# A change to a kernel

A Trainium2 kernel in raw Bass. Each change is traced through the code before it is run; then its result is given, and at the end why.

## The inputs

From the reference program:

~~~python
D_MODEL = 2048
BATCH = 1
SEQ = 256
DEPTH = 1
N_DIFF_HEADS = 8
DIFF_QK_DIM = 64
DIFF_V_DIM = 2 * DIFF_QK_DIM
N_DSA_HEADS = 8
DSA_HEAD_DIM = 128
N_IDX_HEADS = 16
IDX_DIM = 64
INDEX_TOPK = 256
D_FF = ((8 * D_MODEL // 3 + 255) // 256) * 256
ROPE_THETA = 500000.0
ROPE_FRACTION = 4
Q_BLOCK = 128
ADA_CHUNKS = 6
RMS_EPS = 1e-6
DIFF_Q = N_DIFF_HEADS * 2 * DIFF_QK_DIM
DIFF_K = N_DIFF_HEADS * 2 * DIFF_QK_DIM
DIFF_V = N_DIFF_HEADS * DIFF_V_DIM
DSA_Q = N_DSA_HEADS * DSA_HEAD_DIM
DSA_K = DSA_HEAD_DIM
DSA_V = DSA_HEAD_DIM
IDX_Q = N_IDX_HEADS * IDX_DIM
IDX_K = IDX_DIM
IDX_W = N_IDX_HEADS
PROJ_SIZES = (DIFF_Q, DIFF_K, DIFF_V, DSA_Q, DSA_K, DSA_V, IDX_Q, IDX_K, IDX_W)
PROJ_TOTAL = sum(PROJ_SIZES)
MIX_WIDTH = DIFF_V + N_DSA_HEADS * DSA_HEAD_DIM
GRID_W = 64
N_META = 16
EPS = 1e-6
NEG_INF = -1e30
NA_HEADS = 8
NA_HEAD_DIM = 128
NA_WIN_ROWS = 8
NA_WIN_COLS = 16
NA_COL_BLOCK = 16
NA_KEY_COLS = NA_COL_BLOCK + NA_WIN_COLS
MLA_HEADS = 8
MLA_Q_RANK = 512
def setup_inputs(seed=0):
    out = dict(first_inputs(seed))
    for name, value in second_inputs(seed + 1).items():
        if name != "x":
            out[name + "_2"] = value
    return out
def setup_inputs(seed=0):
    import zlib
    import numpy as np
    out = dict(_drawn_inputs(seed))
    spreads = {}
    factors = {'g_ffn_post': 3.429,
     'lambda_q1': 8.0,
     'na_q_g_2': 3.783,
     'na_k_g_2': 3.006,
     'na_meta_bias_2': 11.905,
     'mla_cq_g_2': 4.405,
     'mla_q_g_2': 4.319,
     'mla_k_g_2': 4.763,
     'conv_b_2': 30.433,
     'na_rpb_2': 5.655,
     'na_out_g_2': 2.758,
     'mla_out_g_2': 2.79,
     'ffn_norm_g_2': 4.083}
    for name, (base, spread) in spreads.items():
        noise = np.random.default_rng([zlib.crc32(name.encode()), seed]).standard_normal(out[name].shape)
        drawn = base * np.exp(spread * noise) if base else spread * noise
        out[name] = __import__('jax').numpy.asarray(drawn.astype(out[name].dtype))
    for name, factor in factors.items():
        out[name] = (out[name] * factor).astype(out[name].dtype)
    return out
~~~

## The kernel

This version passes the check below. Parts that the changes do not touch are left out, as marked.

~~~python
from contextlib import ExitStack
import math
import numpy as np
import concourse.bass as bass
from concourse import mybir
from concourse.alu_op_type import AluOpType as ALU
F32 = mybir.dt.float32
F32R = mybir.dt.float32r
I32 = mybir.dt.int32
ACT = mybir.ActivationFunctionType
AX = mybir.AxisListType.X
P = 128
D = 2048
KT = D // P
S = 256
META = 16
N2 = S + META
NC = S + 2
FF = 5632
FT = FF // P
COLS = 512
# ... lines 22 to 44 left out
V_BADA, V_C, V_GAPRE = 0, 96, 112
# ... lines 46 to 60 left out
def constants():
# ... lines 62 to 92 left out
    positions = np.concatenate([META + np.arange(S), [META - 1], np.arange(META - 1)]).astype(np.float32)
# ... lines 94 to 118 left out
def in2_width(i):
    return (PROJ2 - 7 * COLS if ORDER_IN2[i] == 7 else COLS) if i < 8 else 384
# ... lines 121 to 133 left out
    def __init__(self, at=0):
        self.at, self.i, self.per = at, None, 0
# ... lines 136 to 139 left out
        self.at, self.i = self.start + self.per * times, None
# ... lines 141 to 149 left out
        for ins in links:
# ... lines 151 to 153 left out
def program(nc, a):
    with ExitStack() as ctx:
# ... lines 156 to 158 left out
        def place(name, shape, dt=F32, at=None):
            size = 4 * int(np.prod(shape[1:]))
            if at is None:
                at, cursor[0] = cursor[0], (cursor[0] + size + 31) // 32 * 32
            return nc.alloc_sbuf_tensor_at(name, shape, dt, offset=at)
# ... lines 164 to 178 left out
        xmeta = place("xmeta", [META, D], at=x_lo_at)
# ... lines 180 to 204 left out
        mbias = place("mbias", [P, 8, META + 1])
# ... lines 206 to 209 left out
        gpad = place("gpad", [P, 4, NC])
# ... lines 211 to 216 left out
        (turned_m, rows_m), _ = over(acc_at, ("turned_m", [META, 2, P]), ("rows_m", [P, 2, P]))
        turned_k = place("turned_k", [P, 2, 2, P], at=gpad_at)
        mrow_na = place("mrow_na", [P, 2, META], at=gain_at)
        mrow_mla = place("mrow_mla", [P, 2, N2], at=x_lo_at + 4 * 14 * N2)
        assert cursor[0] <= 229344, cursor[0]
        (proj, rope1, posf, causal, vtok, score, relu, selbias, ikk, dout, sheets, turned), end = over(
# ... lines 223 to 225 left out
        assert end <= arena_end, end - arena_end
        vtok_at, sheets_at = arena + 4 * (43 * S + 6 * S + S + 3 * P), end - 12288
        assert vtok_at + 8 * D <= end - 12288 - 4 * 8 * S
# ... lines 229 to 233 left out
        xtok = place("xtok", [P, 2, D], at=vtok_at)
        (packs, lam_in, pos_i), _ = over(sheets_at, ("packs", [P, 4, P]), ("lam_in", [P, 4, 64]),
                                         ("pos_i", [P, S], I32))
        norm_row = place("norm_row", [P, S], at=end - 4 * 2 * 3 * P)
        staged = [place(f"staged{i}", [P, UK * COLS], at=(x_hi_at if i < 4 else arena) + 8192 * (i % 4))
                  for i in range(8)]
        (branch_a, branch_a_ssq), _ = over(arena, ("branch_a", [P, KT, S]),
                                           ("branch_a_ssq", [P, 2, S]))
        branch_f_ssq = place("branch_f_ssq", [P, 2, S], at=x_lo_at + 4 * D)
        res2_ssq = place("res2_ssq", [P, 2, NC], at=arena)
        (proj2, vtok2, sheets2, turned2, na_out, mla_out), end = over(
            arena, ("proj2", [P, 43, N2]), ("vtok2", [P, 3, 8, P]), ("sheets2", [P, 3, 2, N2]),
            ("turned2", [P, 2, 3 * S]), ("na_out", [P, 8, NC]), ("mla_out", [P, 8, NC]))
        assert end <= arena_end, end - arena_end
        sq_wide = place("sq_wide", [P, 7, N2], at=end - 4 * 8 * NC)
        stat2 = place("stat2", [16, 2, N2], at=end - 4 * 2 * 8 * NC - 4 * 2 * 3 * S)
        na_out_ssq = place("na_out_ssq", [P, 2, NC], at=x_hi_at + 4 * 14 * N2)
        mla_out_ssq = place("mla_out_ssq", [P, 2, NC], at=x_hi_at + 4 * 14 * N2)
        rq, rq_neg, rq_meta, rq_meta_neg = iwt[:, :, 0:8], iwt[:, :, 8:16], top8[:, 0:2], top8[:, 2:4]
        bias_na = place("bias_na", [P, 8, 6, 64], at=arena + T2_FREE * N2 * 4)
        bias_raw = place("bias_raw", [P, 8, 6, 64], at=arena + 43 * N2 * 4)
        (rope_s2, rope_c2), _ = over(arena + 43 * N2 * 4 + 12288, ("rope_s2", [64, 2, N2]),
                                     ("rope_c2", [64, 2, N2]))
        out_tok = place("out_tok", [P, 2, COLS], at=arena)
        bank = [ctx.enter_context(nc.psum_tensor(f"bank{i}", [P, COLS], F32)) for i in range(8)]
        ident = cst[:, C_ID:C_ID + P]
        raw_loaded = [sem(f"raw_loaded{i}") for i in range(RAW)]
        raw_free = [sem(f"raw_free{i}") for i in range(RAW)]
        staged_in = [sem(f"staged_in{i}") for i in range(8)]
        staged_used = sem("staged_used")
        x_summed = sem("x_summed")
# ... lines 265 to 275 left out
        meta_in, bias_in, mb_in, pos2_in = sem("meta_in"), sem("bias_in"), sem("meta_bias_in"), sem("pos2_in")
        cleared, packs_turned, vec_ready, csilu_ready = (sem("cleared"), sem("packs_turned"), sem("vec_ready"),
# ... lines 278 to 305 left out
        bias_turned, bias_ready, kpe_ready = sem("bias_turned"), sem("bias_ready"), sem("kpe_ready")
# ... lines 307 to 314 left out
        norms, at = {}, dict(sq=0, col=0, presum=0, norm=0, group=0, use=0, split=0)
        def norm(name, n, dim, groups, uses, split=False, presum=None, given=None, shared=None, direct=0,
                 column=False):
            norms[name] = dict(n=n, dim=dim, groups=groups, uses=uses, split=split, presum=presum, given=given,
                               shared=shared, direct=direct, column=column or presum is not None or given is not None,
                               first=dict(at))
            tiles = 0 if given is not None else sum(len(g) for g in groups) + (shared is not None)
# ... lines 322 to 325 left out
            at["group"] += len(groups) if uses else 0
            at["use"] += len(uses)
            at["split"] += len(uses) if split else 0
        def g_col(v, rows=P):
            return vec[0:rows, v:v + 1]
        def one(rows=P):
            return cst[0:rows, C_ONE:C_ONE + 1]
        qn = lambda h: proj2[:, 2 * h, :]
        qr = lambda h: proj2[0:64, 2 * h + 1, :]
        kn = lambda h: proj2[:, 16 + h, :]
        vv = lambda h: proj2[:, T2_FREE + h, :]
        kr = lambda h: proj2[0:64, T2_FREE + h, :]
        kpe = proj2[0:64, T2_KPE, :]
        kpg = proj2[0:64, T2_CQ, :]
# ... lines 340 to 356 left out
        for part, first_tile in (("na_q0", 0), ("na_q1", 4), ("na_k0", 8), ("na_k1", 12)):
            norm(part, N2, P, [[proj2[:, first_tile + t, :]] for t in range(4)],
                 [(t, proj2[:, first_tile + t, :], g_col(V_NAQ if first_tile < 8 else V_NAK),
                   proj2[:, first_tile + t, :]) for t in range(4)])
        latents = [proj2[:, T2_CQ + t, :] for t in range(6)]
        norm("latent", N2, 512, [latents[0:4], latents[4:6] * 2],
             [(t // 4, latents[t], g_col(V_CQG + t if t < 4 else V_CKVG + t - 4), latents[t]) for t in range(6)])
        norm("na_out", NC, 1024, [[na_out[:, t, :] for t in range(8)]],
             [(0, na_out[:, t, :], g_col(V_NAOUT + t), x_hi[:, t, 0:NC], x_lo[:, t, 0:NC], None)
# ... lines 366 to 369 left out
        norm("mla_out", NC, 1024, [[mla_out[:, t, :] for t in range(8)]],
             [(0, mla_out[:, t, :], g_col(V_MLAOUT + t), x_hi[:, 8 + t, 0:NC], x_lo[:, 8 + t, 0:NC], None)
              for t in range(8)], True, mla_out_ssq, direct=1)
        norm("ffn2", NC, D, [[x_res[:, t, 0:NC] for t in range(KT)]],
             [(0, x_res[:, t, 0:NC], g_col(V_FFN + t), x_hi[:, t, 0:NC], x_lo[:, t, 0:NC], None)
# ... lines 375 to 381 left out
        def square_ring(name):
            return sq if name == "diff" else sq_wide if norms[name]["n"] == N2 and name != "mix" else sq4
# ... lines 384 to 391 left out
        def spread_row(name, g, rows, n):
# ... lines 393 to 398 left out
            return bank[5 if len(norms[name]["groups"]) == 1 else 7 - g % 4][0:rows, 0:n]
        def norm_end(name, what):
            n = norms[name]
            return n["first"][what] + {"norm": 1, "group": len(n["groups"]), "use": len(n["uses"]),
                                       "split": len(n["uses"]), "col": 1 if n["presum"] is not None else
                                       sum(len(g) for g in n["groups"]) + (n["shared"] is not None)}[what]
# ... lines 405 to 421 left out
        def rope_at(buf, r, src):
            rows, width = src.shape[0], int(np.prod(src.shape[1:]))
# ... lines 424 to 426 left out
            return buf[0:rows, r % 2, 0:width]
        K16 = [(4 * q, 4) for q in range(4)]
        K_O = K16[2:] + K16[:2]
        K44 = [(4 * q, 4) for q in range(8)] + [(32 + 3 * q, 3) for q in range(4)]
        FOUR = [P] * 4
        TAIL1 = [P, P, PROJ1 - 42 * P]
        TAIL2 = [P, P, PROJ2 - 30 * P]
# ... lines 434 to 452 left out
        def _(sp):
# ... lines 454 to 478 left out
            load(*unit("w_in", K16[0], ORDER_IN1[0] * COLS, in1_width(0)))
            u.at = 0
            bias = a["na_meta_bias_2"][0]
            def small_loads(part, n):
# ... lines 483 to 490 left out
                elif part == 2 and n == 2:
                    sp.dma_start(mbias[:, :, 1:META + 1], bias.unsqueeze(0).broadcast_to([P, 8, META])).then_inc(
                        mb_in, 16)
            for part in range(4):
                for n, j in enumerate(ORDER_IN1):
# ... lines 496 to 498 left out
                    if part or n:
                        load(*unit("w_in", K16[part], j * COLS, in1_width(n)))
# ... lines 501 to 513 left out
            out1(3, unit("w_gate", K16[0], 0))
            def mlp(gate, up, i, ahead, ada_block=None):
                for q in range(1, 4):
                    if ada_block is not None:
                        ada(q - 1, ada_block * COLS)
                    load(*unit(gate, K16[q], i * COLS))
                if ada_block is not None:
                    ada(3, ada_block * COLS)
                for q in range(4):
                    load(*unit(up, K16[q], i * COLS))
# ... lines 524 to 529 left out
            def plain(w, c0, ncol, ahead):
                for q in range(1, 4):
                    load(*unit(w, K16[q], c0, ncol))
                load(*ahead)
            mlp("w_gate", "w_up", 0, unit("w_gate", K16[0], COLS))
            loop(4, 12, lambda i: mlp("w_gate", "w_up", i + 1, unit("w_gate", K16[0], (i + 2) * COLS), i + ADA_MLP1))
            loop(5, 8, lambda i: mlp("w_gate", "w_up", i + 5, unit("w_gate", K16[0], (i + 6) * COLS)))
            mlp("w_gate", "w_up", 10, unit("w_down", K44[0], 0))
            loop(3, 12, lambda i: down("w_down", i, unit("w_down", K44[0], (i + 1) * COLS)))
            down("w_down", 3, unit("w_in_2", K16[0], 0))
# ... lines 540 to 546 left out
            for i, j in enumerate(ORDER_IN2):
                plain("w_in_2", j * COLS, in2_width(i), unit("w_in_2", K16[0], ORDER_IN2[i + 1] * COLS, in2_width(i + 1))
# ... lines 549 to 553 left out
            for half in range(2):
                for i in range(4):
                    for q in range(2):
                        load(*unit("w_out_2", K16[2 * half + q], i * COLS))
            load(*unit("w_gate_2", K16[0], 0))
            loop(10, 8, lambda i: mlp("w_gate_2", "w_up_2", i, unit("w_gate_2", K16[0], (i + 1) * COLS)))
# ... lines 560 to 563 left out
        def _(pool):
            for b in (packs, newton, rstd):
                pool.memset(b[:], 1.0).then_inc(cleared, 1)
# ... lines 567 to 617 left out
            pool.memset(rows_x[:, :], 0.0).then_inc(cleared, 1)
            pool.wait_ge(cleared, 4)
# ... lines 620 to 653 left out
                        ins = pool.tensor_scalar(diag[:, s, j, :], ident, inv, None, ALU.mult)
                    else:
                        ins = pool.tensor_scalar(diag[:, s, j, :], ident, inv, lamv[:, 5:6], ALU.mult, ALU.mult)
                ins.then_inc(h_normed, 1)
            for g in range(16):
                diagonals(g)
            pool.wait_ge(tile_done, 4 + 4 * BLOCKS_IN1 + 1)
            presum_start("attn_post")
            presum_blocks("attn_post", branch_a, BLOCKS_IN1)
            add_branch("attn_post", branch_a, 0)
            hidden_lows(0)
            pool.wait_ge(tile_done, 4 + 4 * (BLOCKS_OUT1 + 22))
# ... lines 666 to 671 stand in the diff
                pool.wait_ge(lat_high, k + 1)
                pool.tensor_tensor(x_lo[:, 8 + k, :], latents[k], x_hi[:, 8 + k, :], ALU.subtract).then_inc(lat_low, 1)
            def presum_heads(name, out, g0, meta):
                presum_start(name)
                pool.wait_ge(m_taken, meta)
                for h in range(7):
                    pool.wait_ge(h_taken, g0 + h + 1)
                    presum(name, out[:, h, :])
            pool.wait_ge(tile_done, 4 + 4 * BLOCKS_IN2)
            presum_heads("na_out", na_out, 16, 2)
            def key_ready():
                pool.wait_ge(kpe_ready, 1)
                pool.wait_ge(rope_ready, 6)
            rotate_cos("key", key_ready)
# ... lines 686 to 692 left out
            pool.memset(gpad[:, :, S + 1:S + 2], 0.0).then_inc(cleared, 1)
# ... lines 694 to 698 left out
        def _(act):
            d, su, t, ad, ur = Count(), Count(), Count(4), Count(), Count()
            def split(width=UK * COLS, skip=0, used=0, tiles=None):
# ... lines 702 to 708 left out
                act.activation(w_hi[ps][:, 0:width], raw[slot][:, 0:width], ACT.Copy).then_inc(hi_ready, 1)
# ... lines 710 to 713 left out
            def split_block(units, skip=0, width=UK * COLS, behind=UK * COLS, before=None):
                for j in range(1, units + 1):
                    if before:
                        before(j)
                    w = width if units < 12 or j < 8 else 3 * COLS
                    split(w if j < units else behind, skip(j) if callable(skip) else skip, used=j - 1, tiles=0 if j == 1 else None)
                su.at += units - 1
            def take(m, fn, inc=1, b=None):
                act.wait_ge(tile_done, t.value(m + 1))
                fn(bank[m] if b is None else b).then_inc(bank_freed, inc)
# ... lines 724 to 732 left out
            act.wait_ge(cleared, 1)
# ... lines 734 to 745 left out
            for g in range(KT // 2):
                act.wait_ge(x_turned, g + 1)
                act.activation(x_res[:, 2 * g:2 * g + 2, 0:S], bank[g % 2][:, :].rearrange(
                    "p (t n) -> p t n", t=2), ACT.Copy).then_inc(x_copied, 1)
            def take_row(s):
# ... lines 751 to 755 left out
                act.activation(ada_acc[:, :], ada_bank(s)[:, :], ACT.Copy).then_inc(ada_rows, 1)
            def take_columns(s):
                act.wait_ge(ada_cols, s + 1)
                act.activation(mod[:, 4 * ADA_ORDER[s]:4 * ADA_ORDER[s] + 4], bank[7][:, 0:4],
                               ACT.Copy).then_inc(ada_copied, 1)
            def take_ada(sums=bank[4][:, 0:4]):
                act.wait_ge(ada_cols, ad.value(1))
                act.activation(mod[:, bass.ds(ad.value() * 4, 4)], sums, ACT.Copy).then_inc(ada_copied, 1)
# ... lines 764 to 774 left out
            def square_into(name, j, src):
                n, ring = norms[name], square_ring(name)
# ... lines 777 to 781 left out
            def squares(name, after=None, part=None):
# ... lines 783 to 785 left out
                for g, group in enumerate(n["groups"] + shared):
# ... lines 787 to 814 left out
            def rope_rows(n):
# ... lines 816 to 818 left out
                if n == 3:
                    act.wait_ge(cleared, 4)
# ... lines 821 to 839 left out
            for u in range(44):
# ... lines 841 to 852 left out
                if part == 0:
                    tail = in1_width(n) < COLS
                    for m, rows in enumerate(TAIL1 if tail else FOUR):
                        take(m, lambda b: act.activation(proj[0:rows, 4 * ORDER_IN1[n] + m, :], b[0:rows, 0:S],
                                                         ACT.Copy), 2 if tail and m == 2 else 1, in1_bank(u, m))
# ... lines 858 to 892 left out
            def copy_turned(g):
# ... lines 894 to 899 left out
                if g < 16:
                    act.activation(turned[:, s, 0:3 * P], bank[4 * s + 2][:, 0:3 * P], ACT.Copy).then_inc(h_copied, 1)
                else:
                    act.activation(turned2[:, s, 0:COLS], bank[4 * s + 2][:, :], ACT.Copy)
                    act.activation(turned2[0:META, s, COLS:COLS + S], bank[4 * s + 3][0:META, 0:S],
                                   ACT.Copy).then_inc(h_copied, 1)
            def take_out(g):
# ... lines 907 to 911 left out
                act.activation(dst, src, ACT.Copy).then_inc(h_taken, 1)
# ... lines 913 to 947 left out
            def take_branch(branch, i, m, ssq):
# ... lines 949 to 951 left out
                take(m, lambda b: act.activation(branch[:, bass.ds(i * 4 + m, 1), :].rearrange(
                    "p a n -> p (a n)"), b[:, 0:S], ACT.Copy))
# ... lines 954 to 970 left out
            def mlp1(i, before=None, with_ada=False):
                split_block(4, skip=1 if with_ada else 0, before=before)
                for m in range(4):
                    act.wait_ge(hid_low, i * 4 + m + 1)
                    take(m, lambda b: act.activation(gpad[:, m, 0:S], b[:, 0:S], ACT.Silu))
# ... lines 976 to 979 left out
                for m in range(4):
                    act.wait_ge(up_freed, 4 + i * 4 + m + 1)
                    act.activation(hid_hi[:, bass.ds(i * 4 + m, 1), :].rearrange("p a n -> p (a n)"),
                                   gpad[:, m, 0:S], ACT.Copy).then_inc(hid_high, 1)
# ... lines 984 to 988 left out
            act.dma_start(xmeta[0:1, :], a["meta_tokens_2"][META - 1:META, :]).then_inc(meta_in, 16)
            act.dma_start(xmeta[1:META, :], a["meta_tokens_2"][0:META - 1, :]).then_inc(meta_in, 16)
# ... lines 991 to 996 left out
            for g in range(KT // 8):
                act.wait_ge(x_turned, 8 + g + 1)
                act.activation(x_res[:, 8 * g:8 * g + 8, S:N2], bank[5 + g % 2][:, 0:8 * META].rearrange(
                    "p (t n) -> p t n", t=8), ACT.Copy).then_inc(x_copied, 1)
# ... lines 1001 to 1014 left out
            def meta_turned(q):
                act.wait_ge(m_turned, q + 1)
                if q == 1:
                    act.activation(turned_k[:, :, :, :].rearrange("p r k h -> p (r k h)"), bank[6][:, :], ACT.Copy)
                act.activation(turned_m[:, :, :].rearrange("p r h -> p (r h)"), bank[7][0:META, 0:2 * P],
                               ACT.Copy).then_inc(m_copied, 1)
# ... lines 1021 to 1030 left out
            for i, j in enumerate(ORDER_IN2):
                for q in range(1, 5):
                    if i == 0:
                        highs("mix", 4 * q - 4, 4 * q)
                    split(UK * in2_width(i if q < 4 else i + 1), used=q - 1, tiles=0 if q == 1 else None)
                    if q == 2 and 1 <= i < 7:
                        in2_squares(i, ("na_q0", "na_q1", "na_k0", "na_k1", "latent", "latent")[i - 1],
                                    i - 5 if i >= 5 else None)
                    if i == 5 and q == 3:
                        sines(4, [rope2[:, k, :] for k in range(2)])
                su.at += 3
                if i == 7:
# ... lines 1043 to 1049 stand in the diff
                    act.wait_ge(n_lo, norm_end("mix", "split"))
                    act.dma_start(tmp[0:64, 1, :], a["positions_2"][0:1, :].broadcast_to([64, N2])).then_inc(pos2_in, 16)
            def latents_high():
                for k in range(6):
                    act.wait_ge(n_app, norms["latent"]["first"]["use"] + k + 1)
                    act.activation(x_hi[:, 8 + k, :], latents[k], ACT.Copy).then_inc(lat_high, 1)
            heads(16, 24, latents_high)
            def take_queries(j):
                for m in range(4):
                    rows = 64 if m % 2 else P
                    act.wait_ge(tile_done, t.value(m + 1))
                    square_into("mla_q", 4 * j + m, bank[m][0:rows, 0:N2])
                    act.activation(proj2[0:rows, 4 * j + m, :], bank[m][0:rows, 0:N2], ACT.Identity,
# ... lines 1063 to 1070 left out
            for j in range(4):
                if j % 2 == 0:
                    split(tiles=0)
                for m in range(4):
                    h = 2 * j + m // 2
                    take(m, lambda b: act.activation(vv(h) if m % 2 else kn(h), b[:, 0:N2], ACT.Copy))
# ... lines 1077 to 1096 left out
            for m in range(4):
                act.wait_ge(bank_freed, 4 + 4 * (FREED_NA + 3) + m + 1)
                square_into("ffn2", m, x_res[:, 12 + m, 0:NC])
            def mlp2(i, before=None):
                split_block(4, before=before)
                for m in range(4):
                    act.wait_ge(hid_low, (i + 11) * 4 + m + 1)
                    act.wait_ge(tile_done, t.value(m + 1))
                    act.activation(gpad[:, m, 0:1], bank[m][:, S:S + 1], ACT.Copy)
                    act.activation(gpad[:, m, 1:S + 1], bank[m][:, 0:S], ACT.Copy).then_inc(bank_freed, 1)
# ... lines 1107 to 1114 left out
                for m in range(4):
                    act.wait_ge(up_freed, 4 + (i + 11) * 4 + m + 1)
                    act.activation(hid_hi[:, bass.ds(i * 4 + m, 1), :].rearrange("p a n -> p (a n)"),
                                   gpad[:, m, 0:S], ACT.Copy).then_inc(hid_high, 1)
# ... lines 1119 to 1127 left out
            for q in range(8):
# ... lines 1129 to 1131 left out
                act.activation(out_tok[:, q % 2, :], bank[4 + q % 2][:, :], ACT.Copy).then_inc(y_copied, 1)
# ... lines 1133 to 1138 left out
        def _(dve):
            d, ur = Count(), Count()
            chain = Chain(dve, dve_chain)
            def rest(width=UK * COLS):
                slot, ps = ur.at % RAW, d.at % SPLIT
                dve.wait_ge(hi_ready, d.value(1))
                dve.tensor_tensor(w_lo[ps][:, 0:width], raw[slot][:, 0:width], w_hi[ps][:, 0:width],
# ... lines 1146 to 1192 left out
            def modulate_quarter(part):
# ... lines 1194 to 1196 left out
                chain(dve.tensor_tensor(both, both, bias, ALU.add))
                at_ = V_GAPRE + 4 * part
                chain(dve.scalar_tensor_tensor(gain[:, 0, 4 * part:4 * part + 4],
                                               mod[:, SC_A + 4 * part:SC_A + 4 * part + 4], 1.0, vec[:, at_:at_ + 4],
                                               ALU.add, ALU.mult))
            def statistics(name, half=None):
                n = norms[name]
                steps = {None: (0, 1, 2, 3), 0: (0, 1), 1: (2, 3)}[half] if half in (None, 0, 1) else half
                first, cols, groups = n["first"], n["n"], len(n["groups"])
                if n["given"] is not None:
                    v, h, y = newton[:, 0, 0:2], newton[:, 1, 0:2], rstd[:, 0:2]
                elif n["column"]:
                    k = len(blocks(cols))
                    v, h, y = newton[:, 0, 0:k], newton[:, 1, 0:k], rstd[:, 0:k]
                else:
                    v, h = (x[0:groups, 0:cols] for x in ((stat2[:, 0, :], stat2[:, 1, :]) if square_ring(name) is sq_wide
                                                          else (tmp[:, 0, :], tmp[:, 1, :])))
                    y = rstd_rows[0:groups, 0:cols]
                if 0 in steps:
                    if n["given"] is not None:
                        dve.wait_ge(x_summed, 2)
                        dve.wait_ge(cleared, 3)
                        chain(dve.tensor_scalar(v, n["given"][:, :], 1.0 / n["dim"], EPS, ALU.mult, ALU.add))
                    elif n["column"]:
                        dve.wait_ge(n_col, norm_end(name, "col"))
                        chain(*[dve.tensor_scalar(v[0:bn, b:b + 1], column_bank(b)[0:bn, 0:1], 1.0 / n["dim"], EPS,
                                                  ALU.mult, ALU.add) for b, (_, bn) in enumerate(blocks(cols))])
                    else:
                        dve.wait_ge(n_col, norm_end(name, "col"))
                        if first["split"] and square_ring(name) is sq:
                            dve.wait_ge(n_lo, first["split"])
                        chain(dve.tensor_scalar(v, sum_bank(name)[0:groups, 0:cols], 1.0 / n["dim"], EPS, ALU.mult,
# ... lines 1229 to 1277 left out
            def ada_beside(s, q, half):
                at_ = ada_unit_at(s, q)
# ... lines 1280 to 1287 left out
                dve.wait_ge(raw_loaded[at_ % RAW], 16 * (at_ // RAW + 1))
                for k in (2 * half, 2 * half + 1):
                    w = raw[at_ % RAW][:, k * COLS:(k + 1) * COLS]
# ... lines 1291 to 1297 left out
                if half:
                    ins.then_inc(raw_free[at_ % RAW], 1)
# ... lines 1300 to 1309 left out
            for u in range(44):
# ... lines 1311 to 1320 left out
                if part:
                    tail = in1_width(n) < COLS
                    for m, rows in enumerate(TAIL1 if tail else FOUR):
# ... lines 1324 to 1336 left out
            def take_values(first, count, width, dst, meta=None):
                for j in range(count):
                    dve.wait_ge(v_turned, first + j + 1)
                    b = value_bank(first + j)
                    if meta is not None:
                        dve.tensor_copy(meta(j), b[0:META, 2 * P:3 * P])
# ... lines 1343 to 1377 left out
            def mask(g):
# ... lines 1379 to 1392 left out
                if what == "na":
                    links = []
                    for b in range(2):
# ... lines 1396 to 1398 left out
                        links.append(dve.scalar_tensor_tensor(sh[:, b, S:N2], bank[4 * s + b][:, S:N2], NA_SCALE,
                                                              mbias[:, h, 0:META], ALU.mult, ALU.add))
# ... lines 1401 to 1438 left out
            def heads(g0, g1, lead=None):
                meta, keys = g0 // 8 - 2, META if g0 == 16 else N2
# ... lines 1441 to 1491 left out
                    dve.tensor_tensor(gpad[:, m, 0:S], bank[4 + m][:, 0:S], gpad[:, m, 0:S], ALU.mult).then_inc(
                        up_freed, 1)
            mlp1(0, quarters("ffn_pre"))
            loop(4, (8, 12, 12), lambda i: mlp1(i + 1, ada_block=i + ADA_MLP1))
            loop(6, (8, 8, 0), lambda i: mlp1(i + 5))
            def down1(i):
                for j in range(1, 13):
                    rest(3 * COLS if 8 <= j < 12 else UK * COLS)
            loop(4, (12, 12, 0), down1)
            modulation(80, 96, 24)
            chain(dve.tensor_tensor(gain[:, 1, :], mod[:, GT_F:GT_F + KT], vec[:, V_GFPOST:V_GFPOST + KT], ALU.mult))
            statistics("ffn_post")
# ... lines 1504 to 1509 stand in the diff
                    dst = bias_na[:, :, :, :].rearrange("p h r c -> p (h r) c")[:, 8 * j:8 * j + 8, :]
                    dve.tensor_tensor(dst, bank[4 + j % 2][:, :].rearrange("p (r c) -> p r c", r=8),
                                      cst[:, C_COL:C_COL + 64].unsqueeze(1).broadcast_to([P, 8, 64]),
                                      ALU.add).then_inc(bias_ready, 1)
            def meta_mask(q, n):
                dve.wait_ge(m_scored, q + 1)
                if q == 0:
                    both = bank[4][:, 0:2 * META].rearrange("p (r k) -> p r k", r=2)
                    chain(*[dve.scalar_tensor_tensor(mrow_na[32 * j:32 * j + 32, :, :], both[32 * j:32 * j + 32], NA_SCALE,
                                                     mbias[32 * j:32 * j + 32, j:8:4, 0:META], ALU.mult, ALU.add)
                            for j in range(4)])
                    chain(dve.tensor_reduce(mstat[:, 4:6], mrow_na[:, :, :], AX, ALU.max))
                    dve.tensor_scalar(mstat[:, 0:2], mstat[:, 4:6], -1.0, None, ALU.mult).then_inc(m_masked, 1)
                    return
                chain(*[dve.tensor_reduce(mstat[:, 4 + r:5 + r], bank[7 - r][:, 0:n], AX, ALU.max) for r in range(2)])
                dve.tensor_tensor(mstat[:, 0:2], mstat[:, 4:6], rq_meta_neg, ALU.mult).then_inc(m_masked, 1)
            def meta_inverse(q):
                dve.wait_ge(m_exp, q + 1)
                dve.reciprocal(mstat[:, 6:8], mstat[:, 2:4]).then_inc(m_normed, 1)
            def meta_take(q):
                dve.wait_ge(m_back, q + 1)
                for c in range(2):
# ... lines 1532 to 1537 stand in the diff
                    if i == 0:
                        apply("mix", 4 * q - 4, 4 * q)
                    rest(UK * in2_width(i if q < 4 else i + 1))
                    if i == 1 and q >= 2:
                        bias_tiles(2 * q - 4)
                    elif 2 <= i < 6:
                        name = ("na_q0", "na_q1", "na_k0", "na_k1")[i - 2]
                        if q < 3:
                            statistics(name, q - 1)
                        elif q == 4:
                            apply(name)
                    elif i == 6 and q >= 3:
                        statistics("latent", q - 3)
                    elif i == 7 and q == 1:
                        dve.wait_ge(mb_in, 16)
                        chain(dve.tensor_copy(mbias[:, :, 0], mbias[:, :, META]))
                    elif i == 7 and q == 2:
                        apply("latent")
                    elif i == 7 and q == 3:
                        meta_mask(0, META)
# ... lines 1558 to 1626 left out
            def out2(i, first, before=None, beside=None):
# ... lines 1628 to 1630 left out
                    if beside and q == 0:
                        beside(i, 0)
                    rest()
                    if beside:
                        beside(i, q + 1)
                for m in range(4):
                    onto_residual(i, m, 4 * first, NC)
            for i in range(4):
                out2(i, BLOCKS_UP, beside=out2_beside)
            heads(24, 32, lambda: meta_mask(1, N2))
            statistics("mla_out")
            out2(0, BLOCKS_NA, quarters("mla_out", 2))
# ... lines 1643 to 1649 stand in the diff
                        before(q)
                    rest()
                for k, v in enumerate((V_CW0, V_CW1, V_CW2, V_CONVB)):
                    ins = dve.tensor_copy(conv[:, k, :], vec[:, bass.ds(i * 4 + (v if k < 3 else V_CONVB), 4)])
                chain(ins)
                for m in range(4):
                    rest()
                    dve.wait_ge(bank_freed, 4 + 4 * FREED_OUT2 + i * 4 + m + 1)
                    t_ = tmp[:, m % 2, 0:S]
                    if m >= 2:
                        dve.wait_ge(silu_ready, i * 4 + m - 1)
                    chain(dve.tensor_scalar(t_, gpad[:, m, 0:S], conv[:, 0, m:m + 1], conv[:, 3, m:m + 1], ALU.mult,
# ... lines 1662 to 1685 left out
        def _(pe):
# ... lines 1687 to 1694 left out
            def dense(units, rows, hi, lo, n, cols=None, width=COLS, step=1, last_unit=True, base=0, ready=None,
                      bank7=None, tile_ready=None, bank_ready=None, banks=None, lag=4):
                cols = cols or [P * m for m in range(len(rows))]
                for j, (k0, nk) in enumerate(units):
                    ps = d.at % SPLIT
                    if ready:
                        ready(j)
                    pe.wait_ge(raw_free[ur.at % RAW], ur.rounds())
                    wh, wl_ = (w[ps][:, 0:nk * width].rearrange("p (k c) -> p k c", k=nk) for w in (w_hi, w_lo))
                    for m, r in enumerate(rows):
                        if j == 0:
                            free, c_ = (up_freed, up) if base else (bank_freed, t)
                            if lag == 4 or t.at + m >= lag:
                                pe.wait_ge(free, c_.value(m + 5 - lag))
                            if bank_ready:
                                bank_ready(m)
                            if bank7 is not None and m == 3:
                                pe.wait_ge(ada_copied, bank7)
                        c = slice(cols[m], cols[m] + r)
                        out = (banks(m) if banks else bank[base + m])[0:r, 0:n]
                        for k in range(nk):
                            a0 = j == 0 and k == 0
                            if tile_ready and m == 0:
                                pe.wait_ge(n_lo, norms[tile_ready]["first"]["split"] + 4 * j + k + 1)
                            z = j == len(units) - 1 and k == nk - 1
                            pe.matmul(out, wh[:, k, c], hi(k0 + k), start=a0, stop=False)
                            pe.matmul(out, wh[:, k, c], lo(k0 + k), start=False, stop=False)
                            ins = pe.matmul(out, wl_[:, k, c], hi(k0 + k), start=False, stop=z)
                        if j == len(units) - 1:
                            ins.then_inc(tile_done, 1 if m < len(rows) - 1 else 5 - len(rows))
                    if j < len(units) - 1:
                        ins.then_inc(split_used, 1)
                    if last_unit or j < len(units) - 1:
                        d.at += 1
                        ur.at += step(j) if callable(step) else step
                if base:
                    up.at += 4
                else:
                    t.at += 4
            def xs(n):
                return (lambda k: x_hi[:, k, 0:n]), (lambda k: x_lo[:, k, 0:n])
            pe.wait_ge(const_in, 16)
            pe.wait_ge(vec0_in, 48)
            pe.wait_ge(cleared, 1)
            pe.transpose(bank[6][:, 0:P], packs[:, 0, :], ident).then_inc(packs_turned, 1)
            def ada_quarter(s, q):
                if q == 0 and s > 1:
                    pe.wait_ge(ada_copied, s)
                at_ = ada_unit_at(s, q)
                w = staged[4 * s + q] if s < ADA_IN1 else raw[at_ % RAW]
                if s < ADA_IN1:
                    pe.wait_ge(staged_in[4 * s + q], 16)
                else:
                    pe.wait_ge(raw_loaded[at_ % RAW], 16 * (at_ // RAW + 1))
# ... lines 1749 to 1752 left out
                if s >= ADA_IN1:
                    ins.then_inc(raw_free[at_ % RAW], 1)
# ... lines 1755 to 1787 left out
            def collect(name, part=None):
                n = norms[name]
                first, cols, width, groups = n["first"], n["n"], blocks(n["n"]), len(n["groups"])
                if n["column"]:
                    def columns(x, start, stop):
                        for b, (b0, bn) in enumerate(width):
                            ins = pe.matmul(column_bank(b)[0:bn, 0:1], x[:, b0:b0 + bn], one(), start=start, stop=stop)
                        return ins
                    direct = n["direct"] if n["presum"] is not None else len(n["groups"][0])
                    if n["presum"] is not None:
                        pe.wait_ge(n_presum, first["presum"] + 1 + len(n["groups"][0]) - direct)
# ... lines 1799 to 1806 left out
                else:
                    j, last = first["sq"], first["sq"] + sum(len(g) for g in n["groups"]) - (n["shared"] is None)
                    ring = square_ring(name)
# ... lines 1810 to 1815 left out
                    for g, group in enumerate(n["groups"]):
                        for src in group:
# ... lines 1818 to 1822 left out
                            pe.matmul(sum_bank(name)[0:groups, 0:cols], cst[0:rows, c:c + groups],
                                      ring[0:rows, (j - first["sq"]) % ring.shape[1], 0:cols],
                                      start=j == first["sq"], stop=j == last).then_inc(n_col, 1)
                            j += 1
                    if n["shared"] is not None:
                        pe.wait_ge(n_sq, j + 1)
                        rows = n["shared"].shape[0]
                        pe.matmul(sum_bank(name)[0:groups, 0:cols], one(rows).broadcast_to([rows, groups]),
                                  ring[0:rows, (j - first["sq"]) % ring.shape[1], 0:cols], start=False,
                                  stop=True).then_inc(n_col, 1)
            def spread(name, g0=0, g1=None):
                n = norms[name]
                first, cols, width, groups = n["first"], n["n"], blocks(n["n"]), len(n["groups"])
                used = [u[0] for u in n["uses"]]
                pe.wait_ge(n_rstd, first["norm"] + 1)
                for g in range(g0, groups if g1 is None else g1):
                    if g >= 4 and name != "diff":
                        pe.wait_ge(n_app, first["use"] + len([u for u in used if u <= g - 4]))
                    if n["column"]:
                        for b, (b0, bn) in enumerate(width):
                            ins = pe.matmul(spread_row(name, None if name == "attn_pre" else 0, P, cols)[:, b0:b0 + bn], rstd[0:bn, b:b + 1].broadcast_to([bn, P]),
                                            ident[0:bn, 0:bn], start=True, stop=True)
                    else:
                        ins = pe.matmul(spread_row(name, g, P, cols), ident[0:groups, g:g + 1].broadcast_to([groups, P]),
                                        rstd_rows[0:groups, 0:cols], start=True, stop=True)
# ... lines 1848 to 1877 left out
            for u in range(44):
# ... lines 1879 to 1887 left out
                dense([K16[part]], TAIL1 if in1_width(n) < COLS else FOUR, *xs(S), S, width=in1_width(n),
# ... lines 1889 to 1924 left out
            def turn_values(first, tiles, meta, beside=None):
                for j, src in enumerate(tiles):
# ... lines 1927 to 1930 left out
                    if meta:
                        pe.transpose(b[0:META, 2 * P:3 * P], src[:, S:N2], ident)
# ... lines 1933 to 1966 left out
            def scores(g):
# ... lines 1968 to 1982 left out
                else:
                    for m in range(2):
                        b, c = bank[4 * s + m][:, 0:N2], slice(P * m, P * m + P)
                        if what == "na":
                            ins = pe.matmul(b, proj2[:, T2_Q + h, c], proj2[:, T2_K + h, :], start=True, stop=True)
# ... lines 1988 to 1991 left out
            def turn(g):
# ... lines 1993 to 2004 left out
                else:
                    for m in range(2):
# ... lines 2007 to 2009 left out
                        ins = pe.transpose(b3[0:META, P * m:P * m + P], sh[:, S:N2], ident)
                ins.then_inc(h_turned, 1)
            def out(g):
# ... lines 2013 to 2015 left out
                    pe.wait_ge(h_taken, g)
                elif g >= 2:
                    pe.wait_ge(h_taken, g - 1)
                    if kind(g - 2) == "dsa":
                        pe.wait_ge(h_low, g - 2 - 8 + 1)
                b = out_bank(g)
                if g < 16:
                    v = h if what == "diff" else 8
                    pe.matmul(b[:, 0:S], vtok[:, 0, v, :], turned[:, s, 0:S], start=True, stop=True)
                    ins = pe.matmul(b[:, P:S], vtok[:, 1, v, :], turned[:, s, S:S + P], start=False, stop=True,
                                    skip_group_check=True)
                else:
# ... lines 2028 to 2035 stand in the diff
                row = mrow_mla if q else mrow_na
                for r in range(2):
                    for k in range(2 if q else 0):
                        pe.transpose(bank[6][:, 2 * P * r + P * k:2 * P * r + P * k + P], row[:, r, P * k:P * k + P], ident)
                for r in range(2):
                    ins = pe.transpose(bank[7][0:META, P * r:P * r + P], row[:, r, n - META:n], ident)
                ins.then_inc(m_turned, 1)
            def meta_out(q):
                pe.wait_ge(m_copied, q + 1)
                first = 0 if q else 2
                for r in range(2):
                    for k in range(first, 3):
                        for j in range(4):
                            c, h = slice(32 * j, 32 * j + 32), 4 * r + j
                            stay = turned_m[:, r, c] if k == 2 else turned_k[:, r, k, c]
                            ins = pe.matmul(bank[7][c, 2 * P + P * r:3 * P + P * r], stay,
                                            vtok2[0:META if k == 2 else P, k, h, :], start=k == first, stop=k == 2)
# ... lines 2053 to 2058 left out
            def heads(g0, g1, lead=None):
# ... lines 2060 to 2063 left out
                for g in range(g0, g1):
# ... lines 2065 to 2073 left out
                    if g >= 16 and g == g0:
                        meta_turn(q, META if g0 == 16 else N2)
# ... lines 2076 to 2100 left out
            def out1(i, ready=None, bank_ready=None):
                dense(K_O, FOUR, *xs(S), S, step=2, ready=ready, bank_ready=bank_ready)
# ... lines 2103 to 2109 left out
            def mlp1(i, tile_ready=None, ada_block=None):
                dense(K16, FOUR, *xs(S), S, tile_ready=tile_ready, step=1 if ada_block is None else 2)
# ... lines 2112 to 2114 left out
                dense(K16, FOUR, *xs(S), S, base=4, bank7=None if ada_block is None else ada_block + 1)
# ... lines 2116 to 2118 left out
            def down(i, **more):
                dense(K44, FOUR, lambda k: hid_hi[:, k, :], lambda k: hid_lo[:, k, :], S, **more)
# ... lines 2121 to 2127 left out
            for g in range(KT // 8):
                for j in range(8):
                    c = P * (8 * g + j)
                    ins = pe.transpose(bank[5 + g % 2][:, META * j:META * j + META], xmeta[:, c:c + P],
                                       ident[0:META, 0:META])
# ... lines 2133 to 2137 left out
            V2 = [proj2[:, T2_V + h, :] for h in range(8)]
            def meta_scores(q, n):
                pe.wait_ge(n_app, norm_end("mla_k" if q else "na_k1", "use"))
                for r in range(2):
                    out = bank[7 - r][:, 0:n] if q else bank[4][:, n * r:n * r + n]
                    for j in range(4):
                        h = 4 * r + j
                        query, key = (qn(h), kn(h)) if q else (proj2[:, T2_Q + h, :], proj2[:, T2_K + h, N2 - n:N2])
# ... lines 2146 to 2152 left out
            def in2_beside(i, q):
                if i == 1 and q:
                    if q == 1:
                        pe.wait_ge(bias_in, 16 * 16)
                    for j in (2 * q - 2, 2 * q - 1):
                        if j >= 2:
                            pe.wait_ge(bias_ready, j - 1)
# ... lines 2160 to 2162 left out
                elif 2 <= i < 6:
                    name = ("na_q0", "na_q1", "na_k0", "na_k1")[i - 2]
                    if q == 0:
                        pe.wait_ge(bias_ready, 6)
                        collect(name)
                    elif q == 3:
                        spread(name)
                elif i == 6 and q in (0, 2):
                    collect("latent", q // 2)
                elif i == 7 and q == 1:
                    spread("latent")
                elif i == 7 and q == 2:
                    meta_scores(0, META)
                elif i == 7 and q == 3:
                    pe.wait_ge(bank_freed, 4 + 4 * (FREED_IN2 - 1))
# ... lines 2178 to 2187 stand in the diff
            heads(16, 24, values_behind)
            def rotate2(r):
                src, _, _, rot, _, dst = (turns2k + turns2q)[r - len(turns1)]
                pe.wait_ge(r_sin, r + 1)
                pe.wait_ge(r_out, r - 1)
                pe.matmul(turned_at(r, dst), rot, rope_at(rope_s2, r, src), start=True, stop=True).then_inc(r_sum, 1)
            R2 = len(turns1)
            pe.wait_ge(lat_high, 6)
            pe.wait_ge(lat_low, 6)
            pe.wait_ge(h_taken, 23)
            for j in range(4):
                dense([(8, 4)], [P, 64, P, 64], *xs(N2), N2, cols=[0, P, 192, 192 + P], width=384)
                if j == 0:
# ... lines 2201 to 2210 left out
            for j in range(4):
                dense([(0, 2)], FOUR, *kv, N2, cols=[512 * (j % 2) + P * m for m in range(4)], width=1024,
# ... lines 2213 to 2244 left out
            for i in range(4):
                dense(K16[0:2], FOUR, *xs(NC), NC, ready=lambda q: out2_beside(i, q))
# ... lines 2247 to 2251 left out
            dense(K16[2:4], FOUR, *xs(NC), NC, tile_ready="mla_out")
            for i in range(1, 4):
                dense(K16[2:4], FOUR, *xs(NC), NC)
            sums("ffn2")
            def mlp2(i, tile_ready=None):
                dense(K16, FOUR, *xs(NC), NC, tile_ready=tile_ready)
                dense(K16, FOUR, *xs(S), S, base=4)
# ... lines 2259 to 2289 left out
~~~

## The check

Each version is built for the chip and then run in the instruction-level simulator with its race detector on. The run must end, and the outputs must be finite and agree with the reference within bounds. A version can fail by a data race, a semaphore race, a deadlock, NaN or inf, wrong values, a read of memory that it has not written, or a refusal by the build. The simulator fills memory that was never written with NaN and refuses most reads of bytes that still belong to an earlier tile.

## Change 1, to the kernel above

~~~diff
--- before.py
+++ after.py
@@ -666,6 +666,8 @@
             presum_start("ffn_post")
             presum_blocks("ffn_post", branch_f, BLOCKS_OUT1 + 11)
             add_branch("ffn_post", branch_f, KT)
+            pool.memset(vtok2[:, 2, :, :], 0.0).then_inc(cleared, 1)
+            pool.memset(turned2[:, :, 2 * S:3 * S], 0.0).then_inc(cleared, 1)
             pool.wait_ge(pos2_in, 16)
             angles(tmp[0:64, 1, :], (C_FM,), 64, N2, rope2, tmp[0:64, 0, :], turns2[:, :])
             for k in range(6):
@@ -1043,7 +1045,8 @@
                     meta_exp(0, META)
                 tail = in2_width(i) < COLS
                 for m, rows in enumerate(TAIL2 if tail else FOUR):
-                    take(m, lambda b: act.activation(proj2[0:rows, 4 * j + m, :], b[0:rows, 0:N2], ACT.Copy),
+                    take(m, lambda b: act.activation(proj2[0:rows, 4 * j + m, 0:NC if i < 2 else N2],
+                                                     b[0:rows, 0:NC if i < 2 else N2], ACT.Copy),
                          2 if tail and m == 2 else 1)
                 t.at += 4
                 if i == 0:
@@ -1504,6 +1507,7 @@
             dve.wait_ge(bank_freed, 4 + 4 * (FREED_IN2 - 8))
             apply("ffn_post", add=True)
             statistics("mix")
+            dve.wait_ge(cleared, 6)
             def bias_tiles(j0):
                 for j in (j0, j0 + 1):
                     dve.wait_ge(bias_turned, j + 1)
@@ -1532,6 +1536,7 @@
                     dve.tensor_copy((na_out if q == 0 else mla_out)[:, :, S + c],
                                     bank[6][:, 0:8 * 32:32]).then_inc(m_taken, 1)
             def values2(first, j0):
+                dve.wait_ge(cleared, 6)
                 take_values(first, 4, 2, lambda j: vtok2[:, 0:2, j0 + j, :], lambda j: vtok2[0:META, 2, j0 + j, :])
             for i in range(8):
                 for q in range(1, 5):
@@ -1643,7 +1648,7 @@
             for i in range(1, 4):
                 out2(i, BLOCKS_NA)
             statistics("ffn2")
-            dve.wait_ge(cleared, 5)
+            dve.wait_ge(cleared, 7)
             def mlp2(i, before=None):
                 for q in range(4):
                     if before:
@@ -2028,8 +2033,7 @@
                     o = b[:, S:2 * S]
                     pe.matmul(o, vtok2[:, 0, h, :], turned2[:, s, 0:S], start=True, stop=False)
                     pe.matmul(o, vtok2[:, 1, h, :], turned2[:, s, S:2 * S], start=False, stop=False)
-                    ins = pe.matmul(o, vtok2[0:META, 2, h, :], turned2[0:META, s, 2 * S:3 * S], start=False,
-                                    stop=True)
+                    ins = pe.matmul(o, vtok2[:, 2, h, :], turned2[:, s, 2 * S:3 * S], start=False, stop=True)
                 ins.then_inc(h_out, 1)
             def meta_turn(q, n):
                 pe.wait_ge(m_exp, q + 1)
@@ -2178,10 +2182,12 @@
                     pe.wait_ge(n_app, norm_end("latent", "use"))
                     turn_values(9, V2[0:4], True)
             for i in range(8):
-                dense(K16, TAIL2 if in2_width(i) < COLS else FOUR, *xs(N2), N2, width=in2_width(i),
+                n = NC if i < 2 else N2
+                dense(K16, TAIL2 if in2_width(i) < COLS else FOUR, *xs(n), n, width=in2_width(i),
                       ready=lambda q: in2_beside(i, q), tile_ready="mix" if i == 0 else None)
             pe.wait_ge(bank_freed, 4 + 4 * FREED_IN2)
             pe.wait_ge(m_masked, 1)
+            pe.wait_ge(cleared, 6)
             def values_behind():
                 turn_values(13, V2[4:8], True)
                 pe.wait_ge(v_copied, 17)
~~~

### Trace

1. The diff, hunk by hunk.
- Pool gains two memsets after `add_branch("ffn_post", ...)`: `vtok2[:, 2, :, :]` and `turned2[:, :, 2 * S:3 * S]`, each adding 1 to `cleared`.
- ACT drains blocks i < 2 of the second input projection over NC = 258 columns instead of N2 = 272, for source and destination.
- DVE gains `wait_ge(cleared, 6)` after `statistics("mix")` and again in `values2`.
- The DVE wait before `mlp2` goes from 5 to 7.
- The PE matmul in `out(g)` contracts 128 rows of `vtok2[:, 2]` and `turned2[:, s, 512:768]` instead of 16.
- PE `dense` uses n = 258 for i < 2, and PE waits for `cleared` 6 after the eight blocks.

2. The count of `cleared`. The loop `for b in (packs, newton, rstd)` gives 3, and `rows_x` gives 4, confirmed by `pool.wait_ge(cleared, 4)`. The new memsets give 5 and 6, and the `gpad` column gives 7. The old wait for 5 covered `gpad` and now asks for 7. The ACT waits for 1 and 4 and the DVE wait for 3 keep their meaning. All increments come from Pool. The thresholds agree.

3. Could the new waits deadlock? Pool reaches the memsets after `add_branch("ffn_post", ...)`, before `pool.wait_ge(pos2_in, 16)`. DVE waits after its own `apply("ffn_post", add=True)` and `statistics("mix")`. The printed part shows nothing that Pool needs from DVE beyond that point before the memsets. The later `pos2_in` wait depends on the mix splits, but it stands behind the memsets. No cycle is visible.

4. Addresses relative to `arena`. `proj2` takes 43·272·4 = 46784 bytes. `vtok2` is [P, 3, 8, 128], 12288 bytes, spanning 46784–59072. Its index 2 is the last 4096 bytes, 54976–59072. `sheets2` takes 6528 bytes to 65600, and `turned2` takes 6144 bytes to 71744. `na_out` and `mla_out` add 8256 bytes each, so `end` is 88256.

5. What else lives under the `turned2` memset? `stat2` sits at `end - 4*2*8*NC - 4*2*3*S` = 88256 − 16512 − 6144 = 65600, exactly the start of `turned2`, on 16 partitions for 2176 bytes. The memset of slot 0 covers bytes 2048–3072 of the tensor, so it meets 128 bytes of `stat2`. The first `stat2` use is the na_q0 statistics at i = 2, behind the first DVE wait for `cleared` 6. Those writes touch only rows below 16. ACT later rewrites rows 0–15 of both slots with `turned2[0:META, s, COLS:COLS + S]`. Rows 16–127 stay zero. This overlap is ordered and harmless.

6. What lives under the `vtok2` memset? `bias_raw = place("bias_raw", [P, 8, 6, 64], at=arena + 43 * N2 * 4)` begins at 46784 and holds 8·6·64·4 = 12288 bytes, the same span as `vtok2`. Viewed as heads of 1536 bytes, offset 8192 falls inside head 5. The memset therefore covers part of head 5 and all of heads 6 and 7 on every partition.

7. When is `bias_raw` live? PE at i = 1, q = 1 does `pe.wait_ge(bias_in, 16 * 16)`, so sixteen DMAs fill it before then. The matmuls for j = 0..5 then feed `bias_tiles`, which writes groups `8 * j:8 * j + 8`, all 48 of them. The last two tiles draw on the last third, which the memset hits. In the passing code the first `vtok2` write is in `values2`, after the bias has been turned. The memset moves the first write to this address ahead of that, before block i = 0 is even normalised.

8. Is the memset ordered against the PE matmuls that read `bias_raw`? DVE waits for `cleared` 6, then applies "mix". PE at i = 0 has `tile_ready="mix"`, which waits on `n_lo`, so the memset is complete before the bias matmuls of i = 1. The memset thus falls before the read, which makes its order against the loading DMAs decisive.

9. Is the memset ordered against the DMAs? The issuing lines of the bias loads are left out. Pool's new instructions have no wait for `bias_in`, and the diff adds no `cleared` wait to SP or to ACT, the queues that load here. A memset after the DMA zeroes part of head 5 and all of heads 6 and 7 of the bias, and one before it is ordered with it only if the issuer waits on something that follows `cleared` 5. The old load needed only the previous user of the arena to finish. The Trainium skill's DMA page says that only a completion semaphore orders a DMA's data, and no such wait is printed on either side. Suspicion stands: two writers of 54976–59072 with no printed edge.

10. If the loads did come after the memset, would the full-height matmul break? Rows 16–127 of `vtok2[:, 2]` would hold finite bias or leftovers of the load, multiplied by the zero rows of `turned2`. The product is zero, so the value would survive, but those bytes would still belong to `bias_raw`, and the check refuses most such reads.

11. The trimmed columns. The na_q0 squares run at i = 1 and na_q1's at i = 2, so blocks 0 and 1 plausibly fill tiles 0–7; `ORDER_IN2` itself is left out. Their norm is declared with `N2` and covers `proj2[:, first_tile + t, :]`, so columns 258–271 are squared and scaled without being written under this name. Byte 1032 onward of tile 0 holds whatever an earlier arena tensor left. Norm sums are per column, so nothing leaks into columns 0–257. The printed NA scores take queries only from `slice(P * m, P * m + P)`. The slice used by `meta_scores` is left out. Whether the simulator objects depends on how it treats aliased bytes, so this is a second and weaker risk.

12. Bank coverage and operands. `dense` writes `bank[m][0:r, 0:258]` and ACT reads 258 columns, so they agree. The matmul in `out(g)` has 128 partitions on both operands and 256 moving columns into half a bank, which is legal. PE waits for `cleared` 6 before `heads(16, 24, ...)`, which orders the zeros before the full-height reads. The Pool memsets are in SBUF, which Pool may write.

13. Weighing. The counts, the matmul shape and `stat2` close on printed lines. The memset of `vtok2[:, 2]` over the live `bias_raw` does not: its reader is ordered after the memset, and its loader appears unordered with it. Wrong bias values would be the consequence on some schedules, but the race detector should meet the unordered write pair first. Stale query columns rank behind. The forecast is a data race, with some room for a hidden wait that issues the bias loads late.

Verdict before the run: it fails with a data race (chance of passing: 27 in 100).

### Result

The version failed with a data race.

~~~text
RaceCondition: Single-core race (core 0)
WRITE(vtok2_132) without proper synchronization with prior op WRITE(bias_raw_142) that updates bias_in to 176, but this WRITE only waited on bias_in >= 0. The prior op is SDMA packets on HWDGE queue of SP (qSPDynamicHW) engines 0,1,2,3,4,5,6,7,8,9,10,11,12,13,14,15 (#324 on engine 0).
Prior Instruction I-759 :  SP DMACopy out=[dt.float32@bias_raw_142_set+1920:[[3072, 64], [64, 6], [1, 64]]] in=[dt.float32@in_na_rpb_2_set+2432:[[1, 64], [31, 6], [1, 64]]] queue=qSPDynamicHW mode=Copy oob_is_err=True cce_op=AluOpType.bypass single_packet=False ant_dge_precooked=False  update:S[bias_in]+=16
Current Instruction I-1525 :  PL Memset out=[dt.float32@vtok2_132_set+2048:[[3072, 128], [1, 1024]]] mode=Const constant=0  update:S[cleared]++1
~~~

## Trying a fix

Steps 6, 7 and 9 found it: I-1525, the Pool memset of vtok2 index 2, is unordered with I-759, an SP load into bias_raw. One repair has all the bias matmuls finished first: bias_ready 6 before the memset, with turned2 still cleared before stat2 and DVE's early wait lowered to 5.

~~~diff
--- before.py
+++ after.py
@@ -667,8 +667,9 @@
             presum_blocks("ffn_post", branch_f, BLOCKS_OUT1 + 11)
             add_branch("ffn_post", branch_f, KT)
-            pool.memset(vtok2[:, 2, :, :], 0.0).then_inc(cleared, 1)
             pool.memset(turned2[:, :, 2 * S:3 * S], 0.0).then_inc(cleared, 1)
             pool.wait_ge(pos2_in, 16)
             angles(tmp[0:64, 1, :], (C_FM,), 64, N2, rope2, tmp[0:64, 0, :], turns2[:, :])
+            pool.wait_ge(bias_ready, 6)
+            pool.memset(vtok2[:, 2, :, :], 0.0).then_inc(cleared, 1)
             for k in range(6):
                 pool.wait_ge(lat_high, k + 1)
@@ -1508,5 +1509,5 @@
             apply("ffn_post", add=True)
             statistics("mix")
-            dve.wait_ge(cleared, 6)
+            dve.wait_ge(cleared, 5)
             def bias_tiles(j0):
                 for j in (j0, j0 + 1):
~~~

PE waits for bias_in 256, DVE for each bias matmul, and Pool then for bias_ready 6, so loads and reads precede the memset. Count 5 is now turned2 and 6 is vtok2; the waits in values2 and on PE keep 6. Lowering DVE's early wait avoids a cycle through bias_tiles. The chief remaining risk is the trimmed query columns, read over N2 by the norms and possibly refused or left stale; an unseen tenant under turned2 is a smaller one. Chance of passing: 66 in 100.

The patched version read memory that it had not written, or went out of bounds.

~~~text
RuntimeError: Attempt to read data for sbuf tensor proj2_131 (id: 88) accessed memory that's potentially conflicting with
  - hid_hi_62 (line 163, 
~~~

### A second try, on top of the first

The message no longer names bias_raw, and a second fault that the first one hid now shows. The message is cut, but it says that a read of proj2 meets bytes of hid_hi. Blocks i < 2 drain only NC = 258 of N2 = 272 columns, while the norms na_q0 and na_q1 take whole tiles 0 to 7, so columns 258 to 271 are read unwritten. The trimmed drain, together with the trimmed dense, set this off. A repair can write those columns before the first squares. Zeroing them beside the turned2 memset, behind add_branch("ffn_post"), keeps the trim and the norm's width, ring and banks. Every later cleared threshold then rises by one.

~~~diff
--- before.py
+++ after.py
@@ -667,4 +667,5 @@
             presum_blocks("ffn_post", branch_f, BLOCKS_OUT1 + 11)
             add_branch("ffn_post", branch_f, KT)
+            pool.memset(proj2[:, 0:8, NC:N2], 0.0).then_inc(cleared, 1)
             pool.memset(turned2[:, :, 2 * S:3 * S], 0.0).then_inc(cleared, 1)
             pool.wait_ge(pos2_in, 16)
@@ -1509,5 +1510,5 @@
             apply("ffn_post", add=True)
             statistics("mix")
-            dve.wait_ge(cleared, 5)
+            dve.wait_ge(cleared, 6)
             def bias_tiles(j0):
                 for j in (j0, j0 + 1):
@@ -1538,5 +1539,5 @@
                                     bank[6][:, 0:8 * 32:32]).then_inc(m_taken, 1)
             def values2(first, j0):
-                dve.wait_ge(cleared, 6)
+                dve.wait_ge(cleared, 7)
                 take_values(first, 4, 2, lambda j: vtok2[:, 0:2, j0 + j, :], lambda j: vtok2[0:META, 2, j0 + j, :])
             for i in range(8):
@@ -1650,5 +1651,5 @@
                 out2(i, BLOCKS_NA)
             statistics("ffn2")
-            dve.wait_ge(cleared, 7)
+            dve.wait_ge(cleared, 8)
             def mlp2(i, before=None):
                 for q in range(4):
@@ -2189,5 +2190,5 @@
             pe.wait_ge(bank_freed, 4 + 4 * FREED_IN2)
             pe.wait_ge(m_masked, 1)
-            pe.wait_ge(cleared, 6)
+            pe.wait_ge(cleared, 7)
             def values_behind():
                 turn_values(13, V2[4:8], True)
~~~

The counts become proj2 5, turned2 6, vtok2 7 and gpad 8, and each wait follows. DVE waits for 6 before apply("mix"), so PE's tiles and ACT's squares come after the zeros. Zero columns stay finite through EPS and do not mix with columns 0 to 257. Risks are an unseen reader that needs true query columns past 257, and an arena tenant still live under the new memset; both look small. Chance of passing: 77 in 100.

The patched version passed the check.

The run confirms both patches together; no hunk was tested alone, and the patched version was not run on a chip. The last patch cures the refused read: the columns are now written, and DVE's wait for 6, ahead of `apply("mix")`, orders the zeros before the squares. It keeps the trimmed blocks, at the price of one more memset. That blocks 0 and 1 fill tiles 0 to 7 was a guess at the left-out `ORDER_IN2`, and the pass agrees with it.

## Why change 1 failed

The rule of the race is in the Trainium skill's DMA page: the completion semaphore is what tells that the data has landed. Before the change, `vtok2` was first written in `values2`, after the bias matmuls, and that order protected these lines.

The second fault has another rule, the check's own: most reads of bytes that still belong to an earlier tile are refused, even where sums per column would keep the wanted columns right. Before the change the drain wrote all 272 columns that the norms `na_q0` and `na_q1` read.

A chip is exposed to the race too. If the memset lands after the load, part of head 5 and all of heads 6 and 7 are zeroed before PE reads them (not run).

The trace in hindsight. Steps 6 to 9 decided the first failure. Step 9 rested on the left-out bias loads, and the message settles that doubt: SP issues the load that it names, and Pool has no effective wait on `bias_in`. Step 11 described the second fault and ranked it as the weaker risk; the first try's run settles its doubt about aliased bytes, since the read of `proj2` was refused. The slice in `meta_scores` stays unseen, but the patched version passes with zeros in columns 258–271. The patched version also keeps the order of step 5, with `turned2` cleared before `stat2` is used, so its 128-byte overlap did no harm there.

To carry over. When a clear of an aliased buffer is moved earlier than its first former write, list every tensor placed on the same bytes, and look for an order, direct or through other engines, that puts the clear after their DMA loads and their last reads, or before their first load where the cleared values need not survive it. When a write is trimmed, check that each later reader is trimmed too or finds those bytes written.
